# A change to a kernel

A Trainium2 kernel in raw Bass. Each change is traced through the code before it is run; then its result is given, and at the end why.

## The inputs

From the reference program:

~~~python
D_MODEL = 2048
BATCH = 1
SEQ = 256
DEPTH = 1
MLA_HEADS = 8
MLA_Q_RANK = 768
MLA_KV_RANK = 512
MLA_NOPE = 128
MLA_ROPE = 64
MLA_V = 128
ROPE_THETA = 10000.0
Q_BLOCK = 128
NSA_HEADS = 8
NSA_GROUPS = 2
NSA_HPG = NSA_HEADS // NSA_GROUPS
NSA_DK = 192
NSA_DV = 128
CMP_LEN = 32
CMP_STRIDE = 16
CMP_HIDDEN = 256
SLC_LEN = 64
SLC_TOPN = 16
WINDOW = 512
N_BRANCH = 3
NSA_Q_BLOCK = 64
REL_BUCKETS = 32
REL_MAX_DIST = 128
D_FF = 5632
EPS = 1e-6
MIX_WIDTH = MLA_HEADS * MLA_V + NSA_HEADS * NSA_DV
IN_SPLITS = (
    MLA_Q_RANK,
    MLA_KV_RANK,
    MLA_ROPE,
    NSA_HEADS * NSA_DK,
    N_BRANCH * NSA_GROUPS * NSA_DK,
    N_BRANCH * NSA_GROUPS * NSA_DV,
    NSA_HEADS * N_BRANCH,
)
D_IN = sum(IN_SPLITS)
kernel_name = 'hybrid_mla_nsa_macaron_adaln'
_drawn_inputs = setup_inputs
def setup_inputs(seed: int = 0) -> dict:
    key = jax.random.key(seed)
    keys = iter(jax.random.split(key, 40))
    L, D = DEPTH, D_MODEL
    def nrm(shape, s=1.0):
        return jax.random.normal(next(keys), shape, jnp.float32) * s
    def w(shape, fan_in, s=1.0):
        return nrm(shape, s * fan_in ** -0.5)
    def gain(shape):
        return 1.0 + nrm(shape, 0.02)
    return {
        'x': nrm((BATCH, SEQ, D)),
        'c': nrm((BATCH, D)),
        'w_ada': w((L, D, 9 * D), D, 0.5),
        'b_ada': nrm((L, 9 * D), 0.02),
        'norm_ffn1': gain((L, D)),
        'w1_gate': w((L, D, D_FF), D),
        'w1_up': w((L, D, D_FF), D),
        'w1_down': w((L, D_FF, D), D_FF),
        'norm_mix': gain((L, D)),
        'w_in': w((L, D, D_IN), D),
        'mla_q_norm': gain((L, MLA_Q_RANK)),
        'w_uq': w((L, MLA_Q_RANK, MLA_HEADS * (MLA_NOPE + MLA_ROPE)), MLA_Q_RANK),
        'mla_kv_norm': gain((L, MLA_KV_RANK)),
        'w_ukv': w((L, MLA_KV_RANK, MLA_HEADS * (MLA_NOPE + MLA_V)), MLA_KV_RANK),
        'pe_cmp_k': nrm((L, CMP_LEN, NSA_DK), 0.1),
        'w_cmp_k1': w((L, CMP_LEN * NSA_DK, CMP_HIDDEN), CMP_LEN * NSA_DK),
        'w_cmp_k2': w((L, CMP_HIDDEN, NSA_DK), CMP_HIDDEN),
        'pe_cmp_v': nrm((L, CMP_LEN, NSA_DV), 0.1),
        'w_cmp_v1': w((L, CMP_LEN * NSA_DV, CMP_HIDDEN), CMP_LEN * NSA_DV),
        'w_cmp_v2': w((L, CMP_HIDDEN, NSA_DV), CMP_HIDDEN),
        'rel_bias': nrm((REL_BUCKETS, NSA_HEADS), 0.1),
        'w_out': w((L, MIX_WIDTH, D), MIX_WIDTH),
        'norm_ffn2': gain((L, D)),
        'w2_gate': w((L, D, D_FF), D),
        'w2_up': w((L, D, D_FF), D),
        'w2_down': w((L, D_FF, D), D_FF),
        'norm_final': gain((D,)),
    }
def setup_inputs(seed=0):
    import zlib
    import numpy as np
    out = dict(_drawn_inputs(seed))
    spreads = {}
    factors = {'b_ada': 3.779,
     'norm_ffn1': 8.0,
     'norm_mix': 8.0,
     'mla_q_norm': 8.0,
     'mla_kv_norm': 8.0,
     'pe_cmp_k': 8.0,
     'w_cmp_k1': 3.644,
     'w_cmp_k2': 3.633,
     'pe_cmp_v': 40.092,
     'rel_bias': 24.502,
     'norm_ffn2': 23.001,
     'norm_final': 8.504}
    for name, (base, spread) in spreads.items():
        noise = np.random.default_rng([zlib.crc32(name.encode()), seed]).standard_normal(out[name].shape)
        drawn = base * np.exp(spread * noise) if base else spread * noise
        out[name] = __import__('jax').numpy.asarray(drawn.astype(out[name].dtype))
    for name, factor in factors.items():
        out[name] = (out[name] * factor).astype(out[name].dtype)
    return out
~~~

## The kernel

This version passes the check below. Parts that the changes do not touch are left out, as marked.

~~~python
from contextlib import ExitStack
import numpy as np
import concourse.bass as bass
from concourse import mybir
P = 128
F32 = mybir.dt.float32
F32R = mybir.dt.float32r
ALU = mybir.AluOpType
ACT = mybir.ActivationFunctionType
AX = mybir.AxisListType
D, SEQ, FF = 2048, 256, 5632
TT = SEQ // P
KD = D // P
KF = FF // P
CW = 512
Q_RANK, KV_RANK, ROPE, NOPE, VD = 768, 512, 64, 128, 128
HEADS = 8
DK = NOPE + ROPE
GROUPS, HPG = 2, 4
CMP_LEN, CMP_STRIDE, CMP_HID = 32, 16, 256
N_CMP = (SEQ - CMP_LEN) // CMP_STRIDE + 1
BUCKETS, MAX_DIST = 32, 128
EPS = 1e-6
# ... lines 24 to 26 left out
C_Q, C_KV, C_KR = 0, Q_RANK, Q_RANK + KV_RANK
C_NQ = C_KR + ROPE
C_NK = C_NQ + HEADS * DK
C_NV = C_NK + 3 * GROUPS * DK
C_NG = C_NV + 3 * GROUPS * VD
D_IN = C_NG + HEADS * 3
LAST_W = D_IN - (D_IN // CW) * CW
# ... lines 34 to 38 left out
STAGES = {"gu0": (FF // CW, KD), "dn0": (D // CW, KF // 2), "win": (D_IN // CW + 1, KD // 2),
          "uq": (HEADS * DK // CW, Q_RANK // P // 2), "ukv": (HEADS * 2 * P // CW, KV_RANK // P // 2),
          "wout": (D // CW, KD // 2), "gu1": (FF // CW, KD), "dn1": (D // CW, KF // 2)}
# ... lines 42 to 72 left out
    before, steps, uses, last, step = {}, {}, [0, 0], [None, None], 0
# ... lines 74 to 88 left out
class Unit:
    def __init__(self, stage, first, i=None, step=1, times=1):
        self.stage, self.first, self.i, self.step, self.times = stage, first, i, step, times
    def at(self, f):
        v = [f(self.first + r * self.step) for r in range(self.times)]
        if self.i is None or self.times == 1:
            return v[0]
        by = v[1] - v[0]
        assert all(b - a == by for a, b in zip(v, v[1:])), (self.stage, v)
        return self.i * by + v[0]
    def done(self, j):
        return self.at(lambda u: PANELS[self.stage, u, j][0] + 1)
    def slot(self, j):
        return PANELS[self.stage, self.first, j][3]
    def landed(self, j):
        return self.at(lambda u: 16 * PANELS[self.stage, u, j][1])
    def slot_free(self, j):
        if PANELS[self.stage, self.first, j][2] is None:
            return None
        return self.at(lambda u: PANELS[self.stage, u, j][2] + 1)
# ... lines 109 to 138 left out
def decoder_layer(nc, x, c, w_ada, b_ada, norm_ffn1, w1_gate, w1_up, w1_down, norm_mix, w_in,
# ... lines 140 to 154 left out
    out_t = out[0].rearrange("(t p) n -> p t n", p=P)
    with ExitStack() as ctx:
        def sb(name, shape, dt=F32, within=ctx):
            return within.enter_context(nc.sbuf_tensor(name, shape, dt))
        def sem(name):
            return ctx.enter_context(nc.semaphore(name))
        ident = sb("ident", [P, P])
        ones = sb("ones", [P, P])
        x_sb = sb("x_sb", [P, TT, D])
# ... lines 164 to 168 left out
        VROWS = {"ffn1": 0, "mix": 16, "ffn2": 32, "q": 48, "kv": 54, "c": 58}
# ... lines 170 to 173 left out
        stat = sb("stat", [P, 6, 4])
# ... lines 175 to 189 left out
        with ExitStack() as s:
            gate_b = sb("gate_b", [P, D], within=s)
            final_b = sb("final_b", [P, D], within=s)
# ... lines 193 to 215 left out
        with ExitStack() as s:
            proj = sb("proj", [P, TT, D_IN], within=s)
            q_mla = sb("q_mla", [P, TT, HEADS * DK], within=s)
            kT128 = sb("kT128", [P, 6, SEQ], within=s)
            kT64 = sb("kT64", [ROPE, 6, SEQ], within=s)
# ... lines 221 to 223 left out
            with ExitStack() as s2:
                kpe128 = sb("kpe128", [P, CMP_LEN, GROUPS * N_CMP], within=s2)
                kpe64 = sb("kpe64", [ROPE, CMP_LEN, GROUPS * N_CMP], within=s2)
                vpe = sb("vpe", [P, CMP_LEN, GROUPS * N_CMP], within=s2)
            kv_mla = sb("kv_mla", [P, TT, HEADS * 2 * P], within=s)
            with ExitStack() as s2:
# ... lines 230 to 232 left out
                peT = sb("peT", [P, 3, CMP_LEN], within=s2)
# ... lines 234 to 240 left out
        pe_sb = sb("pe_sb", [CMP_LEN, DK + VD])
        rstd_b = sb("rstd_b", [P, SEQ])
        x_sq = sb("x_sq", [P, TT, D // CW])
        cmp_p = norm_tmp
        o_nsa, o_mla = proj[:, :, 0:HEADS * VD], q_mla[:, :, 0:HEADS * VD]
        cmp_pT = kT128[:, 0:2, :]
        NSA = 2 * HEADS
        ps = ctx.enter_context(nc.psum_tensor("ps", [P, 8, CW], F32))
        T_BANK, ADA_BANK, MISC_BANK = 4, 6, 7
# ... lines 250 to 263 left out
        nrm = {n: {m: sem(f"{m}_{n}") for m in ("squares", "mean", "root", "xn_done", "turned", "tmp_done",
                                               "T_hi_done", "T_lo_done")}
               for n in ("ffn1", "mix", "ffn2", "mla", "o", "final")}
        gat = [{n: sem(f"{n}{f}") for n in ("diag_done", "gate_mm", "gate_b_done")} for f in range(3)]
        res = {n: {m: sem(f"{m}_{n}") for m in ("bank_read", "x_added")} for n in ("dn0", "wout", "dn1")}
        copied = {n: sem(f"copied_{n}") for n in ("win", "uq", "ukv")}
# ... lines 270 to 276 stand in the diff
                                 "cmp_turned", "cmp_copied", "cmp_pv", "cmp_o", "cmp_w_landed",
                                 "rope_landed")}
        final_done, final_b_landed, stored = sem("final_done"), sem("final_b_landed"), sem("stored")
        NORM_OF = {"gu0": "ffn1", "win": "mix", "gu1": "ffn2", "wout": "o"}
# ... lines 281 to 286 stand in the diff
        def shift_col(n, k):
            c = SHIFT_OF[n] * KD + k
            return mod_cols[:, c:c + 1]
        ada_by_pe = sem("ada_by_pe")
        def ada_use(q, p):
            return 2 * q + p // RING + 1 + (CMP_PANELS // RING if q >= LATE else 0)
        tile_done = sem("tile_done")
        TILE_BASE, n_units = {}, 0
        for stage in ("dn0", "win", "wout", "dn1"):
# ... lines 296 to 306 left out
        def _(sp):
            def load(U, j, src, width=CW):
                free = U.slot_free(j)
                if free is not None:
                    sp.wait_ge(lo_done, free)
                dst = raw[:, U.slot(j), :].rearrange("p (k n) -> p k n", k=2)[:, :, 0:width]
                sp.dma_start(dst, src).then_inc(raw_landed[U.slot(j)], 16)
            def columns(w, k, U, width=CW):
                return w[:, k:k + 2, bass.ds(U.at(lambda u: u * CW), width)]
            def load_ada(U, e, p):
                col = U.at(lambda u: ada_column(ADA_OF[U.stage, u][e][0]))
                q0, a = ADA_OF[U.stage, U.first][e]
                if p == 0:
                    if ADA_BEFORE[q0][1] is not None:
                        sp.wait_ge(acc_step, U.at(lambda u: ADA_BEFORE[ADA_OF[U.stage, u][e][0]][2]))
                    else:
                        sp.wait_ge(rows_set, 1)
                    sp.dma_start(b_row[0:1, a, :], b_ada[0:1, bass.ds(col * CW, CW)]).then_inc(b_landed[a], 16)
                if U.stage == "start":
                    r = U.first
                    if p % 2:
                        if U.first > 0 or p >= RING:
                            sp.wait_ge(ada_by_pe, r * 4 + (p - RING + 1) // 2)
                    elif U.first > 0 or p >= RING:
                        sp.wait_ge(acc_step, r * START_STEPS + (p - RING + 2 if p >= RING else p - RING + 1))
                elif q0 == LATE and p < RING:
                    sp.wait_ge(A["cw_used"], CMP_PANELS - RING + p + 1)
                elif U.stage == "gu0":
                    sp.wait_ge(acc_step, ada_steps(U, e, max(0, 2 * (p - RING + 1))))
                else:
                    sp.wait_ge(acc_step, ada_steps(U, e, 2 * (p - RING + 1)))
# ... lines 338 to 372 left out
            sp.wait_ge(copied["win"], 1)
            sp.dma_start(w2k[:, :, :], tiles(w_cmp_k2[0])).then_inc(A["cmp_w_landed"], 16)
            sp.dma_start(w2v[:, :, :], tiles(w_cmp_v2[0])).then_inc(A["cmp_w_landed"], 16)
# ... lines 376 to 381 left out
            for m in range(CMP_PANELS):
                l0 = m % 8 * 4
                if m < RING:
                    sp.wait_ge(acc_step, ADA_STEPS[LATE])
                else:
                    sp.wait_ge(A["cw_used"], m - RING + 1)
                rows, src = [(P, k1[0:P]), (ROPE, k1[P:DK]), (P, v1)][m // 8]
                sp.dma_start(ada_raw[0:rows, m % RING, :].rearrange("p (l n) -> p l n", l=4),
                             src[:, l0:l0 + 4, :]).then_inc(ada_landed[m % RING], 16)
                if m == RING:
                    sp.wait_ge(mm_done, Unit("win", STAGES["win"][0] - 1).done(KD // 2 - 1))
                    sp.dma_start(rope_sb[:, :, :, :], rope_c).then_inc(A["rope_landed"], 16)
                    sp.wait_ge(rev_stored, 16)
                    sp.dma_start(bias[:, :, :], bass.AP(tensor=bias_scratch, offset=P - 1,
                                                        ap=[[383, P], [P * 384, HEADS + 1], [1, SEQ]]))\
                        .then_inc(A["bias_landed"], 16)
            for i, (U, j, w) in enumerate(small[RING:]):
# ... lines 399 to 409 left out
            for U in units(sp, "wout", 1, STAGES["wout"][0]):
                load_unit(U, out_rows)
            load_unit(Unit("gu1", 0), gate_up(1))
            for a, b in ((1, 5), (5, STAGES["gu1"][0])):
                for U in units(sp, "gu1", a, b):
                    load_unit(U, gate_up(1))
            load_unit(Unit("dn1", 0), rows_of(down_w[1]))
            sp.wait_ge(gat[2]["gate_b_done"], 4)
            sp.dma_start(final_b[:, :], norm_final.rearrange("(a n) -> a n", a=1).broadcast_to([P, D]))\
# ... lines 419 to 430 stand in the diff
            pool.memset(ones[:, :], 1.0).then_inc(ones_set, 1)
            n_step = 0
            def rotate(t1, t2, cos, sin, tmp):
                nonlocal n_step
                for o, a, b in ((0, t1, cos), (1, t2, sin), (2, t1, sin), (3, t2, cos)):
                    pool.tensor_tensor(tmp[o], a, b, ALU.mult).then_inc(pool_step, 1)
# ... lines 437 to 442 left out
            def round_lo(n, r, T, k):
                pool.wait_ge(nrm[n]["T_hi_done"], r + 1)
                pool.tensor_tensor(T[1][:, k:k + 2, :].rearrange("p k n -> p (k n)"), norm_tmp[:, r % 2, :],
                                   T[0][:, k:k + 2, :].rearrange("p k n -> p (k n)").bitcast(F32), ALU.subtract)\
                    .then_inc(nrm[n]["T_lo_done"], 1)
            for r in range(KD // 2):
                round_lo("ffn1", r, (hT_hi, hT_lo), 2 * r)
            for r in range(5):
                round_lo("mla", r, cqT if r < 3 else ckvT, 2 * r if r < 3 else 2 * r - 6)
            half, hh = ROPE // 2, HEADS // 2
            pool.wait_ge(A["rope_landed"], 16)
            pool.wait_ge(mod_done, LATE)
            for t in range(TT):
                kr = proj[:, t, C_KR:C_KR + ROPE]
                rotate(kr[:, 0:half], kr[:, half:ROPE], rope_sb[:, t, 0, :], rope_sb[:, t, 1, :],
                       [rope_tmp[:, o, 0:half] for o in range(4)])
            pool.wait_ge(copied["uq"], 2 * STAGES["uq"][0])
# ... lines 460 to 466 left out
        def _(pe):
# ... lines 468 to 471 left out
            def panel(U, j, T, k, bank, first, last, width=CW, tile_ready=None):
# ... lines 473 to 475 left out
                for t in range(TT):
                    if tile_ready is not None:
                        tile_ready(t)
                    for kk in range(2):
                        mm = three(ps[:, bank + t, 0:width], T[0][:, k + kk, t * P:(t + 1) * P],
# ... lines 481 to 483 left out
                    if t == 0 and signal_tile:
                        mm.then_inc(tile_done, 1)
                mm.then_inc(mm_done, 1)
            def turn_ada(U, e):
                q = U.at(lambda u: ADA_OF[U.stage, u][e][0])
                a = ADA_OF[U.stage, U.first][e][1]
                pe.wait_ge(acc_step, ada_steps(U, e, START_STEPS if U.stage == "start" else KD))
                if not (U.stage == "start" and U.first == 0):
                    pe.wait_ge(mod_done, q)
                for b in range(4):
                    mm = pe.transpose(ps[:, ADA_BANK, b * P:(b + 1) * P], acc[:, a, b * P:(b + 1) * P], ident[:, :])
                mm.then_inc(acc_turned, 1)
            def start_ada(q, after):
                for p in (1, 3, 5, 7):
                    pe.wait_ge(ada_landed[p % RING], q * 32 + 16 * (p // RING + 1))
                    for kk in range(2):
                        k = 2 * p + kk
                        mm = pe.matmul(ps[0:1, ROW_BANK[q % 2], :], silu_c[:, k:k + 1],
# ... lines 502 to 505 left out
            def turn_norm(n, r, src):
# ... lines 507 to 513 left out
                for kk in range(2):
                    for t in range(TT):
                        dst = ps[:, T_BANK + r % nb, (kk * TT + t) * P:(kk * TT + t + 1) * P]
                        mm = pe.transpose(dst, src(2 * r + kk, t), ident[:, :])
# ... lines 518 to 520 left out
            def spread_rstd(n, bank):
                pe.wait_ge(nrm[n]["xn_done"], 1)
                for t in range(TT):
                    mm = pe.matmul(ps[:, bank, t * P:(t + 1) * P], ones[:, :], diag_r[:, t, :], start=True, stop=True)
# ... lines 525 to 580 left out
            pe.transpose(ps[:, MISC_BANK, 0:NV], v_rows[:, :], ident[0:NV, 0:NV]).then_inc(v_turned, 1)
# ... lines 582 to 584 left out
            def first_panel(j):
                if j % 2 == 0:
                    pe.wait_ge(nrm["ffn1"]["T_lo_done"], j // 2 + 1)
# ... lines 588 to 609 left out
            def first_rounds(n, src, added=None):
                for r in range(NBANKS[n]):
                    if added is not None:
                        pe.wait_ge(added, 2 * (r // 2) + 2)
                    turn_norm(n, r, src)
                    if r == 0 and n in RSTD_USE:
                        spread_rstd(n, MISC_BANK)
# ... lines 617 to 619 left out
            for U in units(pe, "dn0", 1, D // CW):
                down_unit(0, U)
            def project_in(U, width=CW):
                L = STAGES["win"][1]
                for j in range(L):
                    def tile_ready(t):
                        if j == 0 and U.first > 0:
                            pe.wait_ge(copied["win"], U.at(lambda u: 2 * (u - 1) + t + 1))
                        elif j == 0:
                            pe.wait_ge(res["dn0"]["bank_read"], 2 * (D // CW))
                    if U.first == 0:
                        rounds_ahead("mix", j)
                        pe.wait_ge(nrm["mix"]["T_lo_done"], j + 1)
                    panel(U, j, (hT_hi, hT_lo), 2 * j, 0, j == 0, j == L - 1, width, tile_ready)
                    if j == 0 and U.first > 0 and U.first % 2 == 0:
                        turn_ada(before(U), 0)
            pe.wait_ge(mod_done, ADA_OF["win", 1][0][0])
            first_rounds("mix", x_tile, res["dn0"]["x_added"])
# ... lines 638 to 661 stand in the diff
                                      proj[:, t, C_NV + g * VD:C_NV + (g + 1) * VD], ident[:, :])
            mm.then_inc(A["v_turned_c"], 1)
            pe.wait_ge(mod_done, LATE)
            for m in range(CMP_PANELS):
                which, l0 = m // 8, m % 8 * 4
                if m % 8 == 0:
                    pe.wait_ge(A["kpe_done"], (4, 8, 12)[which])
                pe.wait_ge(ada_landed[m % RING], 16 * (2 * LATE + m // RING + 1))
                blocks, rows = ((kpe128, P), (kpe64, ROPE), (vpe, P))[which]
                for l in range(4):
                    mm = pe.matmul(ps[0:GROUPS * N_CMP, 6 + which // 2, 0:CMP_HID], blocks[:, l0 + l, :],
                                   ada_raw[0:rows, m % RING, l * CMP_HID:(l + 1) * CMP_HID],
                                   start=m in (0, 16) and l == 0, stop=m in (15, 23) and l == 3)
                mm.then_inc(A["cw_used"], 1)
# ... lines 676 to 682 stand in the diff
            n = GROUPS * N_CMP
            def turn_hidden():
                pe.wait_ge(nrm["mla"]["tmp_done"], 5)
                pe.wait_ge(A["hid_done"], 2)
                for i in range(4):
                    mm = pe.transpose(ps[:, 4, i * 32:i * 32 + n], hid[:, i // 2, i % 2 * P:(i % 2 + 1) * P],
                                      ident[0:n, 0:n])
                mm.then_inc(A["hid_turned"], 1)
            def compressed_keys():
                pe.wait_ge(A["hidT_copied"], 1)
                pe.wait_ge(A["cmp_w_landed"], 32)
                for rows, c0 in ((P, 0), (ROPE, P)):
                    for i in range(2):
                        mm = pe.matmul(ps[0:rows, 5, c0 // 4:c0 // 4 + n], w2k[:, i, c0:c0 + rows], hidT[:, i, :],
                                       start=i == 0, stop=i == 1)
                mm.then_inc(A["kc_mm"], 1)
            def compressed_values():
                for g in range(GROUPS):
                    for h in range(HPG):
                        for i in range(2):
                            mm = pe.matmul(ps[32 * h:32 * h + N_CMP, 6 + g, h * VD:(h + 1) * VD],
                                           hidT[:, 2 + i, g * N_CMP:(g + 1) * N_CMP], w2v[:, i, :],
                                           start=i == 0, stop=i == 1)
                mm.then_inc(A["kc_mm"], 1)
            between_units = {("uq", 0): turn_hidden, ("uq", 1): compressed_keys, ("uq", 2): compressed_values}
            for stage, T, n0 in (("uq", cqT, 0), ("ukv", ckvT, 3)):
                for u in range(STAGES[stage][0]):
                    L = STAGES[stage][1]
                    b = 2 * ((u + (stage == "ukv")) % 2)
                    def tile_ready(t):
                        if u >= 2:
                            pe.wait_ge(copied[stage], 2 * (u - 2) + t + 1)
                        elif stage == "ukv":
                            pe.wait_ge(copied["uq"], 2 * (u + 1) + t + 1)
                        elif u == 1:
                            pe.wait_ge(A["kpe_done"], 12)
                    for j in range(L):
                        if u == 0:
                            pe.wait_ge(nrm["mla"]["T_lo_done"], n0 + j + 1)
                        panel(Unit(stage, u), j, T, 2 * j, b, j == 0, j == L - 1,
                              tile_ready=tile_ready if j == 0 else None)
# ... lines 724 to 729 stand in the diff
                mm = pe.transpose(ps[0:ROPE, T_BANK, t * P:(t + 1) * P], proj[:, t, C_KR:C_KR + ROPE], ident[:, :])
            mm.then_inc(A["kr_turned"], 1)
            pe.wait_ge(A["kc_copied"], 2)
            pe.wait_ge(A["vc_copied"], 2 * HPG)
            def turn_q(u):
# ... lines 735 to 743 left out
                if e == HEADS:
                    pe.wait_ge(A["cmp_read"], TT)
# ... lines 746 to 748 left out
                for t in range(TT):
                    cols = slice(t * P, (t + 1) * P)
                    cols2 = slice(SEQ + t * P, SEQ + (t + 1) * P)
                    if nsa:
                        q0 = C_NQ + h * DK
                        pe.transpose(ps[:, T_BANK, cols], proj[:, t, q0:q0 + NOPE], ident[:, :])
                        mm = pe.transpose(ps[0:ROPE, T_BANK, cols2], proj[:, t, q0 + NOPE:q0 + DK], ident[:, :])
                    else:
                        pe.transpose(ps[:, T_BANK, cols], q_mla[:, t, h * DK:h * DK + NOPE], ident[:, :])
                        pe.transpose(ps[:, T_BANK, cols2], kv_mla[:, t, h * 2 * P:h * 2 * P + P], ident[:, :])
                        mm = pe.transpose(ps[0:ROPE, T_BANK + 1, cols], q_mla[:, t, h * DK + NOPE:(h + 1) * DK],
                                          ident[:, :])
                mm.then_inc(A["q_turned"], 1)
            def score(u):
# ... lines 763 to 771 left out
                else:
                    pe.wait_ge(copied["ukv"], 2 * STAGES["ukv"][0])
                kx = (1 + u % 2) * GROUPS + h // HPG
                for t in range(TT):
                    w = (t + 1) * P
                    dst = ps[:, 2 + u % 2, t * P:t * P + w]
                    pe.matmul(dst, qkT[:, b, t * P:(t + 1) * P],
                              kT128[:, kx, 0:w] if nsa else qkT[:, b, SEQ:SEQ + w], start=True, stop=False)
                    mm = pe.matmul(dst, qrT[:, b, t * P:(t + 1) * P],
                                   kT64[:, kx, 0:w] if nsa else krT[:, 0:w], start=False, stop=True)
                mm.then_inc(A["scored"], 1)
                if nsa and u % 2 == 0:
                    g = h // HPG
                    for t in range(TT):
                        dst = ps[:, 5, t * SEQ + h * 32:t * SEQ + h * 32 + N_CMP]
                        pe.matmul(dst, qkT[:, b, t * P:(t + 1) * P], kc128[:, g * N_CMP:(g + 1) * N_CMP],
                                  start=True, stop=False)
                        mm = pe.matmul(dst, qrT[:, b, t * P:(t + 1) * P], kc64[:, g * N_CMP:(g + 1) * N_CMP],
                                       start=False, stop=True)
                    mm.then_inc(A["cmp_scored"], 1)
            def turn_p(u):
# ... lines 793 to 797 left out
                for b in range(3):
                    mm = pe.transpose(ps[:, 6 + u % 2, b * P:(b + 1) * P], probs[:, u % 2, b * P:(b + 1) * P],
                                      ident[:, :])
                mm.then_inc(A["p_turned"], 1)
            def times_v(u):
# ... lines 803 to 805 left out
                for t in range(TT):
                    for kt in range(t + 1):
# ... lines 808 to 812 left out
                        mm = pe.matmul(ps[:, u % 2, t * P:(t + 1) * P], probsT[:, u % 2, (t + kt) * P:(t + kt + 1) * P],
                                       v, start=kt == 0, stop=kt == t)
                mm.then_inc(A["pv_done"], 1)
            def turn_cmp():
                pe.wait_ge(A["qk_copied"], 2 * HEADS)
                pe.wait_ge(A["qr_copied"], HEADS)
                for t in range(TT):
                    pe.wait_ge(A["cmp_exped"], t + 1)
                    for g in range(GROUPS):
                        mm = pe.transpose(ps[:, T_BANK + t, g * P:(g + 1) * P], cmp_p[:, t, g * P:(g + 1) * P],
# ... lines 823 to 882 left out
        def _(act):
# ... lines 884 to 913 left out
            def round_hi(n, r, T, k):
# ... lines 915 to 920 left out
                if n == "ffn1":
                    for kk in range(2):
                        at = src[:, kk * SEQ:(kk + 1) * SEQ]
                        ins = act.activation(at, at, ACT.Identity, bias=shift_col(n, k + kk))
                    ins.then_inc(shifted, 1)
                    act.wait_ge(shifted, r + 1)
                if n in ("mix", "ffn2"):
                    for kk in range(2):
                        ins = act.activation(T[:, k + kk, :], src[:, kk * SEQ:(kk + 1) * SEQ], ACT.Identity,
                                             bias=shift_col(n, k + kk))
                else:
                    ins = act.activation(T[:, k:k + 2, :].rearrange("p k n -> p (k n)"), src, ACT.Copy)
# ... lines 933 to 999 left out
            copy_rstd("ffn1", T_BANK)
            for j in range(0, KD, 4):
# ... lines 1002 to 1005 left out
                if j == KD - 4:
# ... lines 1007 to 1015 left out
            for U in units(act, "dn0", 1, D // CW):
                down_unit(0, U)
            def project_in(U):
                for j in range(STAGES["win"][1]):
                    hi(U, j)
                    if j == 1:
                        copy_out("win", before(U), proj, 0)
            fresh_unit("mix", Unit("win", 0), 1, res["dn0"]["x_added"], Unit("dn0", D // CW - 1))
            for U in units(act, "win", 1, STAGES["win"][0] - 1, 2):
# ... lines 1025 to 1043 stand in the diff
            for i in range(2):
                act.wait_ge(A["cw_used"], (16, 24)[i])
                act.activation(hid[:, i, :], ps[0:GROUPS * N_CMP, 6 + i, 0:CMP_HID], ACT.Silu)\
                   .then_inc(A["hid_done"], 1)
            small_units = [("uq", u) for u in range(STAGES["uq"][0])] + [("ukv", u) for u in range(STAGES["ukv"][0])]
            def copy_small(i):
                stage, u = small_units[i]
                copy_out(stage, Unit(stage, u), q_mla if stage == "uq" else kv_mla, 2 * (i % 2))
            for i, (stage, u) in enumerate(small_units):
# ... lines 1053 to 1058 left out
            act.activation(krT[:, :], ps[0:ROPE, T_BANK, 0:SEQ], ACT.Copy).then_inc(A["kr_copied"], 1)
            def copy_q(u):
# ... lines 1061 to 1067 left out
                if nsa:
                    act.activation(qkT[:, e % 2, 0:SEQ], ps[:, T_BANK, 0:SEQ], ACT.Copy)
                    act.activation(qrT[:, e % 2, :], ps[0:ROPE, T_BANK, SEQ:2 * SEQ], ACT.Copy)\
                       .then_inc(A["qk_copied"], 1)
                else:
                    act.activation(qkT[:, e % 2, :], ps[:, T_BANK, :], ACT.Copy).then_inc(A["qk_copied"], 1)
            def exps(u):
                act.wait_ge(A["neg_done"], u + 1)
                for t in range(TT):
                    sl = slice(t * P, t * P + (t + 1) * P)
                    act.activation(probs[:, u % 2, sl], probs[:, u % 2, sl], ACT.Exp, bias=neg_max[:, u, t:t + 1],
                                   scale=SCALE, accum_out=row_sum[:, u, t:t + 1]).then_inc(A["exped"], 1)
            def copy_p(u):
# ... lines 1081 to 1083 left out
                act.activation(probsT[:, u % 2, :], ps[:, 6 + u % 2, 0:3 * P], ACT.Copy).then_inc(A["pT_copied"], 1)
            last = NSA + HEADS
            for s in range(last + 3):
# ... lines 1087 to 1095 left out
                if s == last:
                    for t in range(TT):
                        act.wait_ge(A["cmp_turned"], t + 1)
                        act.activation(cmp_pT[:, t, :], ps[:, T_BANK + t, 0:SEQ], ACT.Copy).then_inc(A["cmp_copied"], 1)
# ... lines 1100 to 1125 left out
        def _(dve):
            steps = 0
            def then_wait(ins):
                nonlocal steps
                steps += 1
                ins.then_inc(dve_step, 1)
                dve.wait_ge(dve_step, steps)
# ... lines 1133 to 1250 left out
            def gate_diag(f, c, seg):
                if c >= 2:
                    dve.wait_ge(gat[f]["gate_mm"], c - 1)
                for b in range(4):
                    col = seg * KD + 4 * c + b
                    ins = dve.tensor_scalar(norm_tmp[:, c % 2, b * P:(b + 1) * P], ident[:, :],
# ... lines 1257 to 1266 left out
            def first_features(i):
                cols = slice(4 * i, 4 * i + 4)
# ... lines 1269 to 1347 left out
            for U in units(dve, "dn0", 1, D // CW):
                down_unit(0, U)
            fresh_unit(Unit("win", 0), "mix", 4, 20, 1,
                       lambda: residual(Unit("dn0", D // CW - 1), gate_b))
            for U in units(dve, "win", 1, STAGES["win"][0] - 1, 2):
                for j in range(8):
                    lo(U, j)
                    ada_between(U, j)
                    if j == 3 and U.first % 2 == 0:
                        sum_ada(before(U), 0)
# ... lines 1358 to 1376 stand in the diff
                        blocks = src(g)[:, 16 * a:16 * a + 16 * N_CMP].rearrange("p (n b) -> p b n", b=16)
# ... lines 1378 to 1383 stand in the diff
                for t in range(TT):
                    at = proj[:, t, c0:c0 + w]
                    dve.tensor_scalar(at, at, stat[:, 5, 2 * i + t:2 * i + t + 1], None, ALU.mult)\
                       .then_inc(nrm["mla"]["xn_done"], 1)
            for j in range(STAGES["uq"][1]):
                lo(Unit("uq", 0), j)
            then_wait(dve.memset(v_cmp[:, :, :], 0.0))
            dve.wait_ge(A["gates_exp"], 1)
            then_wait(dve.tensor_scalar(gates[:, :, :], gates[:, :, :], 1.0, None, ALU.add))
            then_wait(dve.reciprocal(gates[:, :, :], gates[:, :, :]))
            for r in range(5):
                round_tmp("mla", r)
            n = GROUPS * N_CMP
# ... lines 1397 to 1400 left out
            def copy_keys():
                dve.wait_ge(A["kc_mm"], 1)
                dve.tensor_copy(kc128[:, :], ps[:, 5, 0:n]).then_inc(A["kc_copied"], 1)
                dve.tensor_copy(kc64[:, :], ps[0:ROPE, 5, 32:32 + n]).then_inc(A["kc_copied"], 1)
            def copy_values():
                dve.wait_ge(A["kc_mm"], 2)
                for g in range(GROUPS):
                    for h in range(HPG):
                        rows, cols = slice(32 * h, 32 * h + N_CMP), slice(h * VD, (h + 1) * VD)
                        dve.tensor_copy(v_cmp[rows, g, cols], ps[rows, 6 + g, cols]).then_inc(A["vc_copied"], 1)
# ... lines 1411 to 1420 left out
            def copy_qr(u):
                if u >= NSA:
# ... lines 1423 to 1425 left out
                    dve.tensor_copy(qrT[:, e % 2, :], ps[0:ROPE, T_BANK + 1, 0:SEQ]).then_inc(A["qr_copied"], 1)
            def maxima(u):
# ... lines 1428 to 1433 left out
                for t in range(TT):
                    sl = slice(t * P, t * P + (t + 1) * P)
# ... lines 1436 to 1439 left out
                dve.tensor_scalar(neg_max[:, u, :], row_max[:, u, :], -SCALE, None, ALU.mult).then_inc(A["neg_done"], 1)
            def outputs(u):
# ... lines 1442 to 1449 left out
                for t in range(TT):
                    dst, src = o[:, t, h * VD:(h + 1) * VD], ps[:, u % 2, t * P:(t + 1) * P]
                    if nsa and u % 2:
                        dve.wait_ge(A["o_done"], 2 * u)
                        ins = dve.scalar_tensor_tensor(dst, src, coef[:, u, t:t + 1], dst, ALU.mult, ALU.add)
                    else:
                        ins = dve.tensor_scalar(dst, src, coef[:, u, t:t + 1], None, ALU.mult)
# ... lines 1457 to 1475 left out
            def cmp_coef(t):
                s = cmp_stat[:, 2 + t, 0:HEADS]
                dve.wait_ge(A["cmp_exped"], t + 1)
                then_wait(dve.tensor_reduce(s, cmp_view(t, cmp_p[:, t, 0:SEQ]), AX.X, ALU.add))
                then_wait(dve.tensor_scalar(s, s, 1e-30, None, ALU.max))
                then_wait(dve.reciprocal(s, s))
                then_wait(dve.tensor_tensor(s, s, gates[:, t, :].rearrange("p (h b) -> p h b", b=3)[:, :, 0], ALU.mult))
            def cmp_outputs(t):
                for h in range(HEADS):
                    if h % HPG == 0:
                        dve.wait_ge(A["cmp_pv"], 2 * t + h // HPG + 1)
                    dst = o_nsa[:, t, h * VD:(h + 1) * VD]
# ... lines 1488 to 1525 left out
            for U in units(dve, "wout", 1, D // CW):
# ... lines 1527 to 1530 left out
            fresh_unit(Unit("gu1", 0), "ffn2", 7, LATE + 2, 2,
                       lambda: residual(Unit("wout", D // CW - 1), gate2))
            for a, b in ((1, 5), (5, FF // CW)):
                for U in units(dve, "gu1", a, b):
                    gate_up_unit(1, U)
            down_unit(1, Unit("dn1", 0))
            for U in units(dve, "dn1", 1, D // CW):
                down_unit(1, U)
# ... lines 1539 to 1549 stand in the diff
        "norm_final"]
_OUTS = [((1, SEQ, D), "float32")]
def kernel(**inputs):
    import numpy as _np
    import concourse.bacc as _bacc
    from concourse import mybir as _mybir
# ... lines 1556 to 1562 left out
    for i, (shape, dtype) in enumerate(_OUTS):
# ... lines 1564 to 1569 left out
~~~

## The check

Each version is built for the chip and then run in the instruction-level simulator with its race detector on. The run must end, and the outputs must be finite and agree with the reference within bounds. A version can fail by a data race, a semaphore race, a deadlock, NaN or inf, wrong values, a read of memory that it has not written, or a refusal by the build. The simulator fills memory that was never written with NaN and refuses most reads of bytes that still belong to an earlier tile.

## Change 1, to the kernel above

~~~diff
--- before.py
+++ after.py
@@ -270,7 +270,7 @@
         A = {n: sem(n) for n in ("bias_landed", "kr_turned", "kr_copied",
                                  "q_turned", "qk_copied", "qr_copied", "scored", "maxed", "neg_done", "exped",
                                  "p_turned", "pT_copied", "pv_done", "o_done",
-                                 "k_turned", "kT_copied", "v_turned_c", "pe_turned", "cmp_read",
+                                 "k_turned", "kT_copied", "kT64_copied", "v_turned_c", "pe_turned", "cmp_read",
                                  "kpe_done", "cw_used", "hid_done", "hid_turned", "hidT_copied",
                                  "kc_mm", "kc_copied", "vc_copied", "gates_exp",
                                  "gates_done", "cmp_scored", "cmp_ready", "cmp_exped",
@@ -281,6 +281,8 @@
         ada_after = {"gu0": 4, "dn0": 4, "win": 0, "gu1": 4}
         NBANKS = {"ffn1": 1, "mix": 3, "ffn2": 2, "mla": 2, "o": 3}
         ROW_BANK = (MISC_BANK, T_BANK + 1)
+        FINAL_PIECES = [(t, c) for t in range(TT) for c in range(D // CW)]
+        KEY_BANK = (T_BANK, 2, T_BANK)
         SHIFT_OF = {"ffn1": 0, "mix": 3, "ffn2": 6}
         RSTD_USE = {"ffn1": 1, "mix": 2, "ffn2": 3}
         rstd_mm, rstd_b_done, shifted = sem("rstd_mm"), sem("rstd_b_done"), sem("shifted")
@@ -419,12 +421,11 @@
                 .then_inc(final_b_landed, 16)
             for U in units(sp, "dn1", 1, STAGES["dn1"][0]):
                 load_unit(U, rows_of(down_w[1]))
-            for t in range(TT):
-                for h in range(2):
-                    sp.wait_ge(final_done, 2 * t + h + 1)
-                    sl = slice(h * D // 2, (h + 1) * D // 2)
-                    sp.dma_start(out_t[:, t, sl], x_sb[:, t, sl]).then_inc(stored, 16)
-            sp.wait_ge(stored, 16 * 2 * TT)
+            for i, (t, c) in enumerate(FINAL_PIECES):
+                sp.wait_ge(final_done, i + 1)
+                sl = slice(c * CW, (c + 1) * CW)
+                sp.dma_start(out_t[:, t, sl], x_sb[:, t, sl]).then_inc(stored, 16)
+            sp.wait_ge(stored, 16 * TT * (D // CW))
         @block.gpsimd
         def _(pool):
             pool.memset(b_row[:, :, :], 0.0).then_inc(rows_set, 1)
@@ -638,24 +639,27 @@
             project_in(Unit("win", 0))
             for U in units(pe, "win", 1, STAGES["win"][0] - 1, 2):
                 project_in(U)
-            project_in(Unit("win", STAGES["win"][0] - 1), LAST_W)
-            pe.wait_ge(copied["win"], 2 * (C_NV // CW + 1))
-            pe.wait_ge(nrm["mix"]["tmp_done"], KD // 2)
-            for r in range(3):
-                if r > 0:
-                    pe.wait_ge(A["kT_copied"], 2 * r)
+            def turn_keys(r):
                 for i in range(2):
                     for t in range(TT):
                         k0 = C_NK + (2 * r + i) * DK
                         cols = slice(i * SEQ + t * P, i * SEQ + (t + 1) * P)
-                        pe.transpose(ps[:, T_BANK, cols], proj[:, t, k0:k0 + P], ident[:, :])
-                        mm = pe.transpose(ps[0:ROPE, T_BANK + 1, cols], proj[:, t, k0 + P:k0 + DK], ident[:, :])
+                        pe.transpose(ps[:, KEY_BANK[r], cols], proj[:, t, k0:k0 + P], ident[:, :])
+                        mm = pe.transpose(ps[0:ROPE, KEY_BANK[r] + 1, cols], proj[:, t, k0 + P:k0 + DK], ident[:, :])
                 mm.then_inc(A["k_turned"], 1)
             id32 = ident[0:CMP_LEN, 0:CMP_LEN]
-            pe.transpose(ps[:, 3, 0:32], pe_sb[:, 0:P], id32)
-            pe.transpose(ps[0:ROPE, 3, 32:64], pe_sb[:, P:DK], id32)
-            pe.transpose(ps[:, 3, 64:96], pe_sb[:, DK:DK + VD], id32).then_inc(A["pe_turned"], 1)
-            pe.wait_ge(copied["win"], 2 * STAGES["win"][0])
+            pe.transpose(ps[:, MISC_BANK, 0:32], pe_sb[:, 0:P], id32)
+            pe.transpose(ps[0:ROPE, MISC_BANK, 32:64], pe_sb[:, P:DK], id32)
+            pe.transpose(ps[:, MISC_BANK, 64:96], pe_sb[:, DK:DK + VD], id32).then_inc(A["pe_turned"], 1)
+            pe.wait_ge(copied["win"], 2 * ((C_NV - 1) // CW + 1))
+            pe.wait_ge(nrm["mix"]["tmp_done"], KD // 2)
+            turn_keys(0)
+            turn_keys(1)
+            project_in(Unit("win", STAGES["win"][0] - 1), LAST_W)
+            pe.wait_ge(A["kT_copied"], 2)
+            pe.wait_ge(A["kT64_copied"], 2)
+            turn_keys(2)
+            pe.wait_ge(copied["win"], 2 * ((C_NV + GROUPS * VD - 1) // CW + 1))
             for g in range(GROUPS):
                 for t in range(TT):
                     mm = pe.transpose(ps[:, 2, g * SEQ + t * P:g * SEQ + (t + 1) * P],
@@ -676,7 +680,8 @@
                 if m % 3 == 2 and m >= 8 and m < 23:
                     r = (m - 8) // 3
                     if r == 0:
-                        pe.wait_ge(A["kT_copied"], 6)
+                        pe.wait_ge(A["kT_copied"], 3)
+                        pe.wait_ge(A["kT64_copied"], 3)
                         pe.wait_ge(nrm["mla"]["xn_done"], 4)
                     c0 = C_Q if r < 3 else C_KV - 6 * P
                     turn_norm("mla", r, lambda k, t: proj[:, t, c0 + k * P:c0 + (k + 1) * P])
@@ -724,6 +729,7 @@
                     if (stage, u) in between_units:
                         between_units[stage, u]()
             turn_ada(Unit("late", 0), 0)
+            pe.wait_ge(copied["win"], 2 * STAGES["win"][0])
             pe.wait_ge(pool_step, 6 * TT)
             pe.wait_ge(A["hidT_copied"], 1)
             for t in range(TT):
@@ -1025,19 +1031,22 @@
                 project_in(U)
             last_in = Unit("win", STAGES["win"][0] - 1)
             project_in(last_in)
+            def copy_keys(r):
+                act.wait_ge(A["k_turned"], r + 1)
+                act.activation(kT128[:, 2 * r:2 * r + 2, :].rearrange("p k n -> p (k n)"), ps[:, KEY_BANK[r], :],
+                               ACT.Copy).then_inc(A["kT_copied"], 1)
+            copy_keys(0)
+            copy_keys(1)
+            for i, (c0, w) in enumerate(((C_Q, Q_RANK), (C_KV, KV_RANK))):
+                for t in range(TT):
+                    act.activation(q_mla[:, t, c0:c0 + w], proj[:, t, c0:c0 + w], ACT.Square,
+                                   accum_out=stat[:, 0, 2 * i + t:2 * i + t + 1]).then_inc(nrm["mla"]["squares"], 1)
             for j in range(STAGES["uq"][1]):
                 hi(Unit("uq", 0), j)
             copy_out("win", last_in, proj, 0, LAST_W)
-            for r in range(3):
-                act.wait_ge(A["k_turned"], r + 1)
-                act.activation(kT128[:, 2 * r:2 * r + 2, :].rearrange("p k n -> p (k n)"), ps[:, T_BANK, :],
-                               ACT.Copy).then_inc(A["kT_copied"], 1)
+            copy_keys(2)
             act.activation(gates[:, :, :], proj[:, :, C_NG:D_IN], ACT.Exp, scale=-1.0).then_inc(A["gates_exp"], 1)
             load_root_table()
-            for i, (c0, w) in enumerate(((C_Q, Q_RANK), (C_KV, KV_RANK))):
-                for t in range(TT):
-                    act.activation(q_mla[:, t, c0:c0 + w], proj[:, t, c0:c0 + w], ACT.Square,
-                                   accum_out=stat[:, 0, 2 * i + t:2 * i + t + 1]).then_inc(nrm["mla"]["squares"], 1)
             root("mla", 4)
             for r in range(5):
                 round_hi("mla", r, cqT[0] if r < 3 else ckvT[0], 2 * r if r < 3 else 2 * r - 6)
@@ -1358,19 +1367,11 @@
             U = Unit("win", STAGES["win"][0] - 1)
             for j in range(8):
                 lo(U, j)
-            for r in range(3):
+            def copy_rope_keys(r):
                 dve.wait_ge(A["k_turned"], r + 1)
-                dve.tensor_copy(kT64[:, 2 * r:2 * r + 2, :].rearrange("p k n -> p (k n)"), ps[0:ROPE, T_BANK + 1, :])\
-                   .then_inc(A["kT_copied"], 1)
-            dve.wait_ge(A["pe_turned"], 1)
-            for i, rows in enumerate((P, ROPE, P)):
-                ins = dve.tensor_copy(peT[0:rows, i, :], ps[0:rows, 3, 32 * i:32 * i + 32])
-            then_wait(ins)
-            dve.wait_ge(A["kT_copied"], 6)
-            for i, (rows, dst, src) in enumerate(((P, kpe128, lambda g: kT128[:, g, :]), (ROPE, kpe64, lambda g: kT64[:, g, :]),
-                                                  (P, vpe, lambda g: ps[:, 2, g * SEQ:(g + 1) * SEQ]))):
-                if i == 2:
-                    dve.wait_ge(A["v_turned_c"], 1)
+                dve.tensor_copy(kT64[:, 2 * r:2 * r + 2, :].rearrange("p k n -> p (k n)"), ps[0:ROPE, KEY_BANK[r] + 1, :])\
+                   .then_inc(A["kT64_copied"], 1)
+            def add_position(i, rows, dst, src):
                 for g in range(GROUPS):
                     for a in range(2):
                         ls = slice(16 * a, 16 * a + 16)
@@ -1378,6 +1379,19 @@
                         dve.tensor_tensor(dst[:, ls, g * N_CMP:(g + 1) * N_CMP], blocks,
                                           peT[0:rows, i, ls].unsqueeze(2).broadcast_to([rows, 16, N_CMP]), ALU.add)\
                            .then_inc(A["kpe_done"], 1)
+            copy_rope_keys(0)
+            copy_rope_keys(1)
+            dve.wait_ge(A["pe_turned"], 1)
+            for i, rows in enumerate((P, ROPE, P)):
+                ins = dve.tensor_copy(peT[0:rows, i, :], ps[0:rows, MISC_BANK, 32 * i:32 * i + 32])
+            then_wait(ins)
+            dve.wait_ge(A["kT_copied"], 1)
+            add_position(0, P, kpe128, lambda g: kT128[:, g, :])
+            dve.wait_ge(A["kT64_copied"], 1)
+            add_position(1, ROPE, kpe64, lambda g: kT64[:, g, :])
+            copy_rope_keys(2)
+            dve.wait_ge(A["v_turned_c"], 1)
+            add_position(2, P, vpe, lambda g: ps[:, 2, g * SEQ:(g + 1) * SEQ])
             dve.wait_ge(nrm["mla"]["squares"], 4)
             rstd("mla", [(0, TT, Q_RANK), (TT, 2 * TT, KV_RANK)])
             for i, (c0, w) in enumerate(((C_Q, Q_RANK), (C_KV, KV_RANK))):
@@ -1539,11 +1553,10 @@
             residual(Unit("dn1", D // CW - 1), gate_b)
             x_rstd("final")
             dve.wait_ge(final_b_landed, 16)
-            for t in range(TT):
-                for h in range(2):
-                    sl = slice(h * D // 2, (h + 1) * D // 2)
-                    dve.scalar_tensor_tensor(x_sb[:, t, sl], x_sb[:, t, sl], stat[:, 5, t:t + 1], final_b[:, sl],
-                                             ALU.mult, ALU.mult).then_inc(final_done, 1)
+            for t, c in FINAL_PIECES:
+                sl = slice(c * CW, (c + 1) * CW)
+                dve.scalar_tensor_tensor(x_sb[:, t, sl], x_sb[:, t, sl], stat[:, 5, t:t + 1], final_b[:, sl],
+                                         ALU.mult, ALU.mult).then_inc(final_done, 1)
 _INS = ["x", "c", "w_ada", "b_ada", "norm_ffn1", "w1_gate", "w1_up", "w1_down", "norm_mix", "w_in",
         "mla_q_norm", "w_uq", "mla_kv_norm", "w_ukv", "pe_cmp_k", "w_cmp_k1", "w_cmp_k2", "pe_cmp_v",
         "w_cmp_v1", "w_cmp_v2", "rel_bias", "w_out", "norm_ffn2", "w2_gate", "w2_up", "w2_down",
~~~

### Trace

1. Hunks in order.
- Names: semaphore `kT64_copied` is new.
- Constants: `FINAL_PIECES` holds 8 pairs, and `KEY_BANK = (4, 2, 4)`.
- SP: 8 output stores replace 4.
- PE: key transposes r=0,1 move before `win` unit 9 and r=2 after it. The `pe_sb` transposes go to bank 7 instead of 3. `copied["win"]` is waited at a new value, and its full count is waited later.
- PE, `m` loop: `kT_copied` 6 becomes 3 and 3.
- PE, tail: a `copied["win"]` wait is added before the `kr` transposes.
- ACT: two key copies and the squares move before `hi("uq")` and the last `copy_out`.
- DVE: rope-key copies and the position adds are interleaved, and `peT` is read from bank 7.
- DVE: the final scaling is done in 512-column pieces.

2. Constants. C_KV=768, C_KR=1280, C_NQ=1344, C_NK=2880, C_NV=4032, C_NG=4800, D_IN=4824. `win` has units 0..9, unit 9 covering 4608..4823 (LAST_W=216).

3. Are the key columns in `proj` before `turn_keys(0)`? r=0 reads 2880..3263, r=1 reads 3264..3647 and r=2 reads 3648..4031, so the last unit touched is 7. The wait is `2 * ((C_NV - 1) // CW + 1)` = 16, both tiles of units 0..7. ACT copies unit 7 inside its `project_in` of unit 8 at j=1, ahead of anything that needs unit 9. PE's own `tile_ready` for unit 8, t=1, already waited for 2*7+2=16. The data is there and no cycle forms.

4. Are banks 4,5 and 2,3 free at that point? Banks 4,5 last held the `mix` transposes, and `nrm["mix"]["tmp_done"]` ≥ 8 precedes `turn_keys(0)`. Banks 2,3 could hold `gu0` results. Unit 0's `tile_ready` waited `res["dn0"]["bank_read"]` ≥ 8, and `win` itself writes banks 0,1 only. Both pairs are free.

5. Bank 7 for `pe_sb`, now issued before the `tmp_done` wait. Its previous content was `spread_rstd("mix", MISC_BANK)`. Does a reader remain? During unit 0 PE waited `T_lo_done` up to 8, which comes after `T_hi_done`, after the normalised rounds that use the spread rstd. That read is finished. The landing wait for `pe_sb` is in left-out lines. The removed predecessors were compute semaphores, and of them 16 on `copied["win"]` and the `mix` completion had already been met during units 0 and 8.

6. Next use of bank 7: the value compression at m=16, `6 + which // 2` = 7. PE first waits `kpe_done` ≥ 12. DVE increments that only after the `peT` copies and `then_wait(ins)`. PE's write is therefore behind DVE's read of bank 7.

7. Unit 9 and deadlock.
- PE issues k_turned 1 and 2, then unit 9, whose first panel waits `copied["win"]` 17 and 18. ACT supplies these at j=1 of its own unit 9.
- ACT finishes `hi(9, 0..7)` and then waits k_turned 1 and 2, already issued ahead of unit 9.
- DVE finishes `lo(9, 0..7)` before `copy_rope_keys(0)`.
- PE then waits `kT_copied` ≥ 2 and `kT64_copied` ≥ 2. ACT's two copies precede `hi("uq")`, and DVE needs only `pe_turned` and `kT_copied` ≥ 1 beyond its own copies.
- k_turned 3 follows, which `copy_keys(2)` and `copy_rope_keys(2)` await.
No engine awaits something behind its own block.

8. Overwrites after unit 9. `turn_keys(2)` writes banks 4,5 after both copies of r=0 and r=1, and the value transposes write bank 2 after the same waits. Their columns are 4032..4287, units 7 and 8. The wait is 2*(4287//512+1)=18, enough. Bank 5 in the `mla` rounds is reused after `kT64_copied` ≥ 3, bank 4 after `kT_copied` ≥ 3. Each semaphore now has a single engine incrementing it, so neither count is ambiguous.

9. The removed early wait `copied["win"]` ≥ 20 also guarded banks 0,1 against `uq` unit 0, which starts at b=0. For `uq`, u=0, `tile_ready` waits on nothing. Does PE overwrite unit 9's sums before ACT's `copy_out`? PE first waits `nrm["mla"]["T_lo_done"]` ≥ 1. Pool increments it after `T_hi_done` ≥ 1, and ACT's `round_hi("mla", 0, ...)` stands after `copy_out("win", last_in, proj, 0, LAST_W)`. The Trainium skill's PSUM page describes the ScalarE queue as strict FIFO, so the chain reaches the copy through its completion order. A second path is `xn_done` ≥ 4, which needs ACT's `root("mla", 4)`, also after the copy. Bank 0,1 reuse is ordered.

10. Other readers of unit 9. The gate exponent is on ACT after `copy_out`. The two are neighbours on one engine with `copy_keys(2)` between, the same distance or less than before: earlier three key copies stood there, none of whose k_turned waits covered unit 9. The self-wait, if any, is inside the unseen `copy_out`. One ACT instruction still intervenes, gated on k_turned 3. Values for later branches (4288..4799) are read by `times_v`, after the new `copied["win"]` ≥ 20.

11. The moved squares. They read 0..1279, units 0..2. ACT has just waited k_turned 2, which PE signalled after `copied["win"]` ≥ 16, so the reads are ordered. DVE's in-place scaling waits `squares` ≥ 4. They write `q_mla` as scratch, now possibly while unit 9's matmuls read `hT_hi`/`hT_lo`. The allocation lines of `hT` are left out. `proj`, in the same scope as `q_mla`, is already written while `hT` is live, but that does not settle the addresses. No printed line shows an overlap. The same applies to `kT128`, `kT64`, `peT` and `kpe128`.

12. Position adds. i=0 reads `kT128[:, 0:2]`, written by `copy_keys(0)` and covered by `kT_copied` ≥ 1. i=1 reads `kT64[:, 0:2]`, covered by `kT64_copied` ≥ 1. i=2 waits `v_turned_c`. Each add makes 2*2=4 increments, giving 4, 8, 12, which match PE's waits. Both SBUF inputs start at partition 0, and i=2 has only one PSUM input.

13. Bank conflicts. While PE writes 2..5, ACT reads unit 8 in 0,1. While PE runs unit 9 in 0,1, ACT reads 4 and 2, and DVE reads 5, 3 and 7. While PE writes 4,5 for r=2, the earlier readers are done. No engine pair meets in one bank.

14. Final stores. DVE makes 8 increments of `final_done`. SP waits 1..8 in the same `FINAL_PIECES` order and then `stored` ≥ 16*2*4=128, which equals 8 stores. Pieces are disjoint, so a later multiply never touches a store in flight.

15. Weighing. No fault is found. The riskiest access is `uq` unit 0 overwriting banks 0,1 without the old full wait; it is closed by `pe.wait_ge(nrm["mla"]["T_lo_done"], n0 + j + 1)` through ACT's later `round_hi`. Hidden buffer overlap and unseen waits on `kT_copied` leave a small remainder. The forecast is a pass.

Verdict before the run: it passes the check (chance of passing: 85 in 100).

### Result

The version failed with a data race.

~~~text
RaceCondition: Single-core race (core 0)
READ(proj) without proper synchronization with prior op WRITE(proj) which is Activation instruction #496, but this READ is only synchronized with Activation instructions through #488.
Prior Instruction I-7345 : ACT Activation wait:S[tile_done]>=14 out=[dt.float32@proj_set+4608:[[9648, 128], [1, 216]]] in=[dt.float32@ps_set:[[4096, 128], [1, 216]], 0, 1, 0] func=ActivationFunctionType.Copy  update:S[copied_win]++1
Current Instruction I-7350 : ACT Activation out=[dt.float32@gates_set:[[48, 128], [1, 48]]] in=[dt.float32@proj_set+4800:[[9648, 128], [4824, 2], [1, 24]], 0, -1, 0] func=ActivationFunctionType.Exp  update:S[gates_exp]++1
~~~

## Trying a fix

The message reports a read of `proj` from element 4800 by the gate `Exp`, I-7350, against ACT's own `Copy`, I-7345 (#496), which writes 216 columns from 4608: unit 9's first tile. The read is ordered only behind ACT through #488. Step 10 named this pair, but neighbouring on one engine is not completion. Before the change, all three key copies followed `copy_out`. PE's `kT_copied` waits for r=1 and r=2 covered ACT copies behind it, and the third `k_turned` carried that completion back to ACT. Moving `copy_keys(0)` and `copy_keys(1)` ahead of `copy_out` set the fault off: `k_turned` 3 now proves only those earlier copies. ACT must wait for both tiles of unit 9, `copied["win"]` 20. Waiting directly before `Exp` keeps the new order. The moved squares read units 0..2, covered through `k_turned`.

~~~diff
--- before.py
+++ after.py
@@ -1046,4 +1046,5 @@
             copy_out("win", last_in, proj, 0, LAST_W)
             copy_keys(2)
+            act.wait_ge(copied["win"], 2 * STAGES["win"][0])
             act.activation(gates[:, :, :], proj[:, :, C_NG:D_IN], ACT.Exp, scale=-1.0).then_inc(A["gates_exp"], 1)
             load_root_table()
~~~

Ten `win` units with two copies each make 20, the count that PE already awaits before the `kr` transposes. The new wait covers both unit 9 tiles that `Exp` reads, and every increment stands earlier on ACT, so it cannot block on later work. The other moved reads have waits on their producers: keys, position adds, value transposes and banks 0,1. A race hidden behind the first, in buffers or helpers left out, is the remaining risk; a pass is likely. Chance of passing: 87 in 100.

The patched version passed the check.

The run confirms that a wait for 20 on `copied["win"]` before the gate `Exp` clears the race and that the check meets no second fault behind it; the patched version was not run on a chip. The patch cures the fault: both tiles that `Exp` reads are counted, so no order is added beyond the need. It gives up only the overlap of `Exp` with those copies; the change's new order stays.

## Why change 1 failed

The deciding rule is the message's: program order on ACT does not cover a read after a write. Before the change, `pe.wait_ge(A["kT_copied"], 2 * r)` at r=2 needed ACT's second key copy, issued after `copy_out`, so ACT's third `k_turned` wait covered both tiles.

On a chip the outcome is unclear (not run). The Trainium skill's VectorE page measured stale same-engine reads, including a ScalarE accumulator output, but says one intervening DVE op removed the effect. Here tile 1's copy (for tile 0) and `copy_keys(2)` intervene. No page promises that this suffices on ScalarE.

The trace in hindsight. Step 10 reached the exact pair and dismissed it. It said the pair stood at "the same distance or less than before" and that earlier there were key copies "none of whose k_turned waits covered unit 9". The removed `pe.wait_ge(A["kT_copied"], 2 * r)` contradicts that. Asking which ACT increments can satisfy the new `kT_copied` wait of 2 would have shown that both come before `copy_out`.

Step 10 also leaned on "One ACT instruction still intervenes", which is distance, and on a possible self-wait "inside the unseen `copy_out`", which would have had to stand after the last copy. Step 15's "No fault is found" rests on that dismissal, and it named another access as the riskiest.

Step 7 listed the same copies and waits but tested them only for a cycle. Step 9's chain holds: another engine waits there on an ACT increment that stands after `copy_out`, and the check counts such an increment as covering the ACT instructions before it, as the message's "through #488" shows. `Exp` had no such wait.

To carry over. When copies that signal another engine are moved ahead of a write on their own engine, recompute what each returning wait proves about that write. A later read on the same engine may have been ordered only by that round trip.
